# Cross-attention scores of the first token tile: all four heads computed ahead into the idle `hp` and `y` PSUM banks

A Trainium2 kernel in raw Bass, reviewed for correctness before it was run.

## The reference

~~~python
import math
import jax, jax.numpy as jnp
from jax import lax
import numpy as np
D_MODEL = 1024
BATCH = 1
SEQ = 256
DEPTH = 1
HEAD_DIM = 64
N_HEADS_MOBA = 8
N_HEADS_FOX = 8
MOBA_WIDTH = N_HEADS_MOBA * HEAD_DIM
FOX_WIDTH = N_HEADS_FOX * HEAD_DIM
MIX_WIDTH = MOBA_WIDTH + FOX_WIDTH
IN_WIDTH = 3 * MOBA_WIDTH + 3 * FOX_WIDTH + N_HEADS_FOX
MOBA_BLOCK = 256
MOBA_TOPK = 3
MOBA_QCHUNK = 64
FOX_QBLOCK = 128
N_BUCKETS = 32
MAX_DISTANCE = 128
N_MEM = 256
XATTN_HEADS = 4
XATTN_HEAD_DIM = D_MODEL // XATTN_HEADS
PEER_HEADS = 8
PEER_NKEYS = 128
PEER_N_EXPERTS = PEER_NKEYS * PEER_NKEYS
PEER_TOPK = 16
PEER_DKEY = 128
PEER_TOKEN_CHUNK = 128
EPS = 1e-6
NEG_INF = -1e30
kernel_name = "hymba_moba_fox_peer_layer"
def rmsnorm(x, g):
    xf = x.astype(jnp.float32)
    y = xf * lax.rsqrt(jnp.mean(xf * xf, axis=-1, keepdims=True) + EPS)
    return (y * g.astype(jnp.float32)).astype(x.dtype)
def t5_bucket(dist):
    max_exact = N_BUCKETS // 2
    d = jnp.maximum(dist, 0)
    df = jnp.maximum(d, 1).astype(jnp.float32)
    large = max_exact + (jnp.log(df / max_exact) / math.log(MAX_DISTANCE / max_exact)
                         * (N_BUCKETS - max_exact)).astype(jnp.int32)
    large = jnp.minimum(large, N_BUCKETS - 1)
    return jnp.where(d < max_exact, d, large)
def moba_attention(q, k, v, rel_bias):
    B, S, H, Dh = q.shape
    scale = Dh ** -0.5
    pad = (-S) % MOBA_BLOCK
    kp = jnp.pad(k, ((0, 0), (0, pad), (0, 0), (0, 0)))
    vp = jnp.pad(v, ((0, 0), (0, pad), (0, 0), (0, 0)))
    nblk = (S + pad) // MOBA_BLOCK
    kk = min(MOBA_TOPK, nblk)
    kh = kp.reshape(B, nblk, MOBA_BLOCK, H, Dh).transpose(0, 3, 1, 2, 4)
    vh = vp.reshape(B, nblk, MOBA_BLOCK, H, Dh).transpose(0, 3, 1, 2, 4)
    kmean = jnp.mean(kh.astype(jnp.float32), axis=3).astype(q.dtype)
    nq = S // MOBA_QCHUNK
    qc = q.reshape(B * nq, MOBA_QCHUNK, H, Dh)
    b_idx = jnp.repeat(jnp.arange(B, dtype=jnp.int32), nq)
    c_idx = jnp.tile(jnp.arange(nq, dtype=jnp.int32), B)
    head_ix = jnp.arange(H)
    offs = jnp.arange(MOBA_BLOCK, dtype=jnp.int32)
    blk = jnp.arange(nblk, dtype=jnp.int32)
    def one_chunk(args):
        qb, b, c = args
        kb, vb, km = kh[b], vh[b], kmean[b]
        t = c * MOBA_QCHUNK + jnp.arange(MOBA_QCHUNK, dtype=jnp.int32)
        i = (c * MOBA_QCHUNK) // MOBA_BLOCK
        bs = jnp.einsum('qhd,hnd->qhn', qb, km).astype(jnp.float32)
        bs = jnp.where(blk[None, None, :] < i, bs, NEG_INF)
        _, sel = lax.top_k(bs, kk)
        sel_valid = jnp.arange(kk)[None, None, :] < i
        ks = kb[head_ix[None, :, None], sel]
        vs = vb[head_ix[None, :, None], sel]
        s_sel = jnp.einsum('qhd,qhrld->qhrl', qb, ks).astype(jnp.float32) * scale
        kpos_sel = sel[..., None] * MOBA_BLOCK + offs
        bias_sel = rel_bias[t5_bucket(t[:, None, None, None] - kpos_sel),
                            head_ix[None, :, None, None]].astype(jnp.float32)
        s_sel = jnp.where(sel_valid[..., None], s_sel + bias_sel, NEG_INF)
        ko = lax.dynamic_index_in_dim(kb, i, axis=1, keepdims=False)
        vo = lax.dynamic_index_in_dim(vb, i, axis=1, keepdims=False)
        s_own = jnp.einsum('qhd,hld->qhl', qb, ko).astype(jnp.float32) * scale
        dist_own = t[:, None] - (i * MOBA_BLOCK + offs)[None, :]
        bias_own = rel_bias[t5_bucket(dist_own)].astype(jnp.float32).transpose(0, 2, 1)
        s_own = jnp.where((dist_own >= 0)[:, None, :], s_own + bias_own, NEG_INF)
        qn = qb.shape[0]
        logits = jnp.concatenate([s_sel.reshape(qn, H, kk * MOBA_BLOCK), s_own], axis=-1)
        p = jax.nn.softmax(logits, axis=-1).astype(v.dtype)
        p_sel = p[..., :kk * MOBA_BLOCK].reshape(qn, H, kk, MOBA_BLOCK)
        p_own = p[..., kk * MOBA_BLOCK:]
        return (jnp.einsum('qhrl,qhrld->qhd', p_sel, vs)
                + jnp.einsum('qhl,hld->qhd', p_own, vo))
    out = lax.map(one_chunk, (qc, b_idx, c_idx))
    return out.reshape(B, S, H, Dh)
def forgetting_attention(q, k, v, f_logit):
    B, S, H, Dh = q.shape
    scale = Dh ** -0.5
    c = jnp.cumsum(jax.nn.log_sigmoid(f_logit.astype(jnp.float32)), axis=1)
    cT = c.transpose(0, 2, 1)
    nqb = S // FOX_QBLOCK
    qb = q.reshape(B, nqb, FOX_QBLOCK, H, Dh).transpose(1, 0, 2, 3, 4)
    cb = c.reshape(B, nqb, FOX_QBLOCK, H).transpose(1, 0, 3, 2)
    kpos = jnp.arange(S, dtype=jnp.int32)
    def one_block(args):
        qq, cq, j = args
        s = jnp.einsum('bqhd,bkhd->bhqk', qq, k).astype(jnp.float32) * scale
        decay = cq[..., None] - cT[:, :, None, :]
        tpos = j * FOX_QBLOCK + jnp.arange(FOX_QBLOCK, dtype=jnp.int32)
        mask = kpos[None, :] <= tpos[:, None]
        s = jnp.where(mask, s + decay, NEG_INF)
        p = jax.nn.softmax(s, axis=-1).astype(v.dtype)
        return jnp.einsum('bhqk,bkhd->bqhd', p, v)
    out = lax.map(one_block, (qb, cb, jnp.arange(nqb, dtype=jnp.int32)))
    return out.transpose(1, 0, 2, 3, 4).reshape(B, S, H, Dh)
def hybrid_mixer(h, w_in, b_forget, rel_bias, g_moba_out, g_fox_out, w_out):
    B, S, _ = h.shape
    proj = h @ w_in
    cuts = np.cumsum([MOBA_WIDTH] * 3 + [FOX_WIDTH] * 3).tolist()
    qm, km, vm, qf, kf, vf, fl = jnp.split(proj, cuts, axis=-1)
    hd = lambda a, n: a.reshape(B, S, n, HEAD_DIM)
    o_a = moba_attention(hd(qm, N_HEADS_MOBA), hd(km, N_HEADS_MOBA), hd(vm, N_HEADS_MOBA), rel_bias)
    o_b = forgetting_attention(hd(qf, N_HEADS_FOX), hd(kf, N_HEADS_FOX), hd(vf, N_HEADS_FOX),
                               fl + b_forget)
    o = jnp.concatenate([rmsnorm(o_a.reshape(B, S, MOBA_WIDTH), g_moba_out),
                         rmsnorm(o_b.reshape(B, S, FOX_WIDTH), g_fox_out)], axis=-1)
    return o @ w_out
def memory_cross_attention(h, mem_n, w_q, w_k, w_v, w_o):
    B, S, _ = h.shape
    M = mem_n.shape[1]
    q = (h @ w_q).reshape(B, S, XATTN_HEADS, XATTN_HEAD_DIM)
    k = (mem_n @ w_k).reshape(B, M, XATTN_HEADS, XATTN_HEAD_DIM)
    v = (mem_n @ w_v).reshape(B, M, XATTN_HEADS, XATTN_HEAD_DIM)
    s = jnp.einsum('bshd,bmhd->bhsm', q, k).astype(jnp.float32) * XATTN_HEAD_DIM ** -0.5
    p = jax.nn.softmax(s, axis=-1).astype(v.dtype)
    o = jnp.einsum('bhsm,bmhd->bshd', p, v).reshape(B, S, D_MODEL)
    return o @ w_o
def peer_ffn(h, w_query, sub_keys_1, sub_keys_2, expert_down, expert_up):
    B, S, D = h.shape
    T = B * S
    hc = h.reshape(T // PEER_TOKEN_CHUNK, PEER_TOKEN_CHUNK, D)
    half = PEER_DKEY // 2
    def one_chunk(xc):
        C = xc.shape[0]
        qr = (xc @ w_query).reshape(C, PEER_HEADS, 2, half)
        s1 = jnp.einsum('chd,hnd->chn', qr[:, :, 0], sub_keys_1).astype(jnp.float32)
        s2 = jnp.einsum('chd,hnd->chn', qr[:, :, 1], sub_keys_2).astype(jnp.float32)
        v1, i1 = lax.top_k(s1, PEER_TOPK)
        v2, i2 = lax.top_k(s2, PEER_TOPK)
        cand = (v1[..., :, None] + v2[..., None, :]).reshape(C, PEER_HEADS, PEER_TOPK * PEER_TOPK)
        cand_idx = (i1[..., :, None] * PEER_NKEYS + i2[..., None, :]).reshape(
            C, PEER_HEADS, PEER_TOPK * PEER_TOPK)
        top_s, pos = lax.top_k(cand, PEER_TOPK)
        eidx = jnp.take_along_axis(cand_idx, pos, axis=-1)
        g = jax.nn.softmax(top_s, axis=-1)
        u = expert_down[eidx]
        a = jax.nn.gelu(jnp.einsum('cd,chkd->chk', xc, u).astype(jnp.float32), approximate=False)
        vv = expert_up[eidx]
        return jnp.einsum('chk,chkd->cd', (g * a).astype(vv.dtype), vv)
    return lax.map(one_chunk, hc).reshape(B, S, D)
def setup_inputs(seed: int = 0) -> dict:
    key = jax.random.key(seed)
    ks = jax.random.split(key, 24)
    nrm = lambda k, shape, s: jax.random.normal(k, shape, jnp.float32) * s
    gain = lambda k, shape: 1.0 + 0.01 * jax.random.normal(k, shape, jnp.float32)
    L = DEPTH
    return {
        "x": nrm(ks[0], (BATCH, SEQ, D_MODEL), 1.0),
        "mem": nrm(ks[1], (BATCH, N_MEM, D_MODEL), 1.0),
        "norm_mix": gain(ks[2], (L, D_MODEL)),
        "w_in": nrm(ks[3], (L, D_MODEL, IN_WIDTH), D_MODEL ** -0.5),
        "b_forget": 2.0 + 0.1 * jax.random.normal(ks[4], (L, N_HEADS_FOX), jnp.float32),
        "rel_bias": nrm(ks[5], (N_BUCKETS, N_HEADS_MOBA), 0.5),
        "g_moba_out": gain(ks[6], (L, MOBA_WIDTH)),
        "g_fox_out": gain(ks[7], (L, FOX_WIDTH)),
        "w_out": nrm(ks[8], (L, MIX_WIDTH, D_MODEL), MIX_WIDTH ** -0.5),
        "norm_xattn": gain(ks[9], (L, D_MODEL)),
        "norm_mem": gain(ks[10], (L, D_MODEL)),
        "w_xq": nrm(ks[11], (L, D_MODEL, D_MODEL), D_MODEL ** -0.5),
        "w_xk": nrm(ks[12], (L, D_MODEL, D_MODEL), D_MODEL ** -0.5),
        "w_xv": nrm(ks[13], (L, D_MODEL, D_MODEL), D_MODEL ** -0.5),
        "w_xo": nrm(ks[14], (L, D_MODEL, D_MODEL), D_MODEL ** -0.5),
        "norm_ffn": gain(ks[15], (L, D_MODEL)),
        "w_peer_query": nrm(ks[16], (L, D_MODEL, PEER_HEADS * PEER_DKEY), D_MODEL ** -0.5),
        "peer_subkeys_1": nrm(ks[17], (L, PEER_HEADS, PEER_NKEYS, PEER_DKEY // 2), (PEER_DKEY // 2) ** -0.5),
        "peer_subkeys_2": nrm(ks[18], (L, PEER_HEADS, PEER_NKEYS, PEER_DKEY // 2), (PEER_DKEY // 2) ** -0.5),
        "peer_expert_down": nrm(ks[19], (L, PEER_N_EXPERTS, D_MODEL), D_MODEL ** -0.5),
        "peer_expert_up": nrm(ks[20], (L, PEER_N_EXPERTS, D_MODEL), PEER_HEADS ** -0.5),
        "norm_final": gain(ks[21], (D_MODEL,)),
    }
def reference(x, mem, norm_mix, w_in, b_forget, rel_bias, g_moba_out, g_fox_out, w_out,
              norm_xattn, norm_mem, w_xq, w_xk, w_xv, w_xo, norm_ffn, w_peer_query,
              peer_subkeys_1, peer_subkeys_2, peer_expert_down, peer_expert_up, norm_final):
    for l in range(DEPTH):
        h = rmsnorm(x, norm_mix[l])
        x = x + hybrid_mixer(h, w_in[l], b_forget[l], rel_bias, g_moba_out[l], g_fox_out[l], w_out[l])
        h = rmsnorm(x, norm_xattn[l])
        mem_n = rmsnorm(mem, norm_mem[l])
        x = x + memory_cross_attention(h, mem_n, w_xq[l], w_xk[l], w_xv[l], w_xo[l])
        h = rmsnorm(x, norm_ffn[l])
        x = x + peer_ffn(h, w_peer_query[l], peer_subkeys_1[l], peer_subkeys_2[l],
                         peer_expert_down[l], peer_expert_up[l])
    return rmsnorm(x, norm_final)
_drawn_inputs = setup_inputs
def setup_inputs(seed=0):
    import zlib
    import numpy as np
    out = dict(_drawn_inputs(seed))
    spreads = {}
    factors = {'norm_mix': 3.129,
     'g_moba_out': 5.164,
     'g_fox_out': 5.415,
     'norm_xattn': 8.0,
     'norm_mem': 8.0,
     'norm_ffn': 35.944,
     'norm_final': 30.019}
    for name, (base, spread) in spreads.items():
        noise = np.random.default_rng([zlib.crc32(name.encode()), seed]).standard_normal(out[name].shape)
        drawn = base * np.exp(spread * noise) if base else spread * noise
        out[name] = __import__('jax').numpy.asarray(drawn.astype(out[name].dtype))
    for name, factor in factors.items():
        out[name] = (out[name] * factor).astype(out[name].dtype)
    return out
~~~

## The kernel before

This version passed the check below.

Parts that the change does not touch are left out, as marked.

~~~python
import math
from contextlib import ExitStack
import numpy as np
import concourse.bass as bass
from concourse import mybir
P = 128
D = 1024
SEQ = 256
T = SEQ // P
M = 256
KC = D // P
HD = 64
NH = 8
BLK = 512
XH_N, XHD = 4, 256
PH, PK = 8, 16
NKEY = 128
N_BUCKETS, MAX_DISTANCE = 32, 128
EPS = 1e-6
NEG = -1e30
W_SLOTS = 6
HC = BLK // 2
U = 2
DEPTH = 3
GPH = PK // U
GPT = PH * GPH
FDIST = 384
# ... lines 28 to 41 left out
def hybrid_layer(nc, A, out, bias_scratch):
    f32, i32, u32, f32r = mybir.dt.float32, mybir.dt.int32, mybir.dt.uint32, mybir.dt.float32r
    ALU, ACT, AX = mybir.AluOpType, mybir.ActivationFunctionType, mybir.AxisListType
# ... lines 45 to 50 left out
    BN = {key: n for n, key in enumerate(blocks)}
    halves = [(name, b, i) for name, b in blocks if name in ("w_xk", "w_xv", "w_in") for i in range(2)]
    HN = {key: q for q, key in enumerate(halves)}
# ... lines 54 to 64 left out
    def xheads(t):
        out = [("xS", t, 0), ("xS", t, 1)]
        for h in range(XH_N):
            out += [("xnorm", t, h), ("xPT", t, h)]
            if h + 2 < XH_N:
                out += [("xS", t, h + 2)]
            if h > 0:
                out += [("xO", t, h - 1)]
        return out + [("xO", t, XH_N - 1)]
    ROOT_AT = 14
    def half_job(q):
        name, b, i = halves[q]
        return {"w_xk": ("mK", b, i), "w_xv": ("mV", b, i), "w_in": ("winv" if i == 0 else "wina", b, i)}[name]
    def projections(lo, hi):
        out = []
        for q in range(lo, hi):
            out += [("split", q + 2, 0)] if q + 2 < len(halves) else []
            out += [half_job(q)]
        return out
    main = [("root_m", 0, 0), ("scale_m", 0, 0), ("root_m", 0, 1), ("scale_m", 0, 1), ("gains", 0, 0),
            ("memT", 0, 0), ("memT", 0, 1), ("memT", 1, 0), ("memT", 1, 1), ("m_parts", 0, 0),
            ("m_parts", 1, 0), ("split", 0, 0), ("split", 1, 0), ("bias", 0, 0), ("root_h", 0, 0), ("root_h", 1, 0),
            ("scale_h", 0, 0), ("scale_h", 1, 0), half_job(0)]
    main += [("hT", t, i) for t in range(T) for i in range(2)] + [("split", 2, 0)] + projections(1, 2)
    main += projections(2, 3) + [("h_parts", 0, 0), ("h_parts", 1, 0), ("f_parts", 0, 0)]
    main += projections(3, 8) + [("forget", 0, 0)]
    main += projections(8, 10) + [("fsum", 0, 0)] + projections(10, len(halves))
    main += heads(0, 0, 2 * NH) + [("o_out", 0, 0), ("o_out", 0, 1), ("o_root", 0, 0), ("o_root", 0, 1)]
    main += [("S", 1, 0), ("S", 1, 1), ("skT", 0, 0), ("skT", 0, 1), ("o_scale", 0, 0)] + heads(1, 0, NH)[2:]
    main += [("oT", 0, 0), ("oT", 0, 1), ("wout", 0, 0), ("wout", 0, 1)]
    fox = heads(1, NH, 2 * NH)
    main += fox[:ROOT_AT] + [("root_x", 0, 0)] + fox[ROOT_AT:ROOT_AT + 6] + [("scale_x", 0, 0)] + fox[ROOT_AT + 6:]
    main += [("o_out", 1, 0), ("o_out", 1, 1), ("o_root", 1, 0), ("o_root", 1, 1)]
    main += [("xT", 0, 0), ("xT", 0, 1), ("xq", 0, 0), ("xq", 0, 1), ("o_scale", 1, 0)]
    xh = xheads(0)
    main += xh[:2] + [("oT", 1, 0), ("oT", 1, 1)] + xh[2:]
    main += [("sqrt_table", 0, 0), ("xo", 0, 0), ("xo", 0, 1), ("root_p", 0, 0), ("wout", 1, 0), ("scale_p", 0, 0), ("y_start", 0, 0),
             ("pT", 0, 0), ("pT", 0, 1), ("start", 0, 0), ("wq_first", 0, 0), ("sc_first", 0, 0),
             ("sc_first", 0, 1), ("top", 0, 0), ("wout", 1, 1), ("wq", 0, 0), ("sc", 0, 0), ("sc", 0, 1)]
    slots = [(0, ("wq", 0, 1)), (3, ("sc", 0, 2)), (3, ("sc", 0, 3)),
             (5, ("root_x", 1, 0)), (6, ("scale_x", 1, 0)), (7, ("xT", 1, 0)), (7, ("xT", 1, 1)),
             (10, ("xq", 1, 0)), (13, ("xq", 1, 1))]
    for h in range(XH_N):
        slots += [(17 + 4 * h, ("xS", 1, h)), (20 + 4 * h, ("xnorm", 1, h)), (21 + 4 * h, ("xPT", 1, h)),
                  (24 + 4 * h, ("xO", 1, h))]
    slots += [(39, ("xo", 1, 0)), (42, ("xo", 1, 1)), (44, ("root_p", 1, 0)), (45, ("scale_p", 1, 0)),
              (46, ("pT", 1, 0)), (46, ("pT", 1, 1)), (49, ("wq", 1, 0)), (52, ("sc", 1, 0)), (52, ("sc", 1, 1)),
              (54, ("wq", 1, 1)), (57, ("sc", 1, 2)), (57, ("sc", 1, 3))]
    OWN = ("root_x", "scale_x", "xnorm", "root_p", "scale_p")
    LAG = 2
    def after_group(g, products):
        if products:
            own = [(at, i, st) for i, (at, st) in enumerate(slots) if at == g]
            own.sort(key=lambda e: (e[2][0] in ("xPT",), e[1]))
        else:
            own = [(at, i, st) for i, (at, st) in enumerate(slots)
                   if (at if st[0] in OWN else at + LAG) == g]
            own.sort(key=lambda e: (e[2][0] in ("xPT",), e[1]))
        return [st for _, _, st in own]
    def block_heads(t, b):
        return range(1 if t == 0 and b == 0 else 4 * b, 4 * b + 4)
    TOP_AT = {1: "keys", 2: "sums", 3: "experts"}
    ordered = main + [st for g in range(GPT) for st in after_group(g, True)]
    v_jobs = [st for st in ordered if st[0] in ("gains", "memT", "hT", "forget", "skT", "winv", "S", "oT", "wout",
                                                "xT", "xO", "xo", "pT")]
    a_jobs = [st for st in ordered if st[0] in ("bias", "mK", "mV", "wina", "PT", "xS", "xPT", "xq", "wq", "sc",
                                                "wq_first", "sc_first")]
    VN = {key: n for n, key in enumerate(v_jobs)}
    AN = {key: n for n, key in enumerate(a_jobs)}
    ctx = ExitStack()
    with ctx:
        def sb(name, shape, dt=f32):
            return ctx.enter_context(nc.sbuf_tensor(name, shape, dt))
        def pb(name, shape, dt=f32):
            return ctx.enter_context(nc.psum_tensor(name, shape, dt))
        def sem(name):
            return ctx.enter_context(nc.semaphore(name))
        first = ExitStack()
        with first:
            W_r, SPARE_r, QKVB_r, XH_r, SG_r = [
                first.enter_context(nc.sbuf_tensor(name + "_r", shape, f32r))
                for name, shape in (("weights", [P, W_SLOTS, KC * BLK]), ("spare", [P, 4, D]), ("qkvb", [P, 8, D]),
                                    ("x_and_h", [P, T, 2, D]), ("scaled_gffn", [P, 2, D]))]
        W = sb("weights", [P, W_SLOTS, KC * BLK])
        SPARE = sb("spare", [P, 4, D])
        QKVB = sb("qkvb", [P, 8, D])
        XH = sb("x_and_h", [P, T, 2, D])
        SG = sb("scaled_gffn", [P, 2, D])
        Q = QKVB[:, 0:2, :].rearrange("p t (c x) -> p t c x", c=KC)
        K = QKVB[:, 2:4, :].rearrange("p t (c x) -> p t c x", c=KC)
        V = QKVB[:, 4:6, :]
        B = QKVB[:, 6:8, :].rearrange("p a (h x) -> p (a h) x", h=4)
        X = [XH[:, t, 0, :] for t in range(T)]
        HTpage = [XH[:, t, 1, :] for t in range(T)]
        HT = [h.rearrange("p (c x) -> p c x", c=KC) for h in HTpage]
        KM = sb("mem_k", [P, KC, M])
        VM = sb("mem_v", [P, 2, D])
        XS = SG[:, 0, :]
        XQ = XS[:, :].rearrange("p (c x) -> p c x", c=KC)
        gffn = SG[:, 1, :]
        ident = sb("ident", [P, P])
        FM = sb("fox_mask", [P, SEQ])
        Ssb = sb("s_sb", [P, 2, SEQ])
        Pr = sb("probs", [P, 2, SEQ])
        PT = sb("probs_t", [P, 2, SEQ])
# ... lines 170 to 198 left out
        IDX = sb("expert_idx", [P, 3, PK])
        GATE = sb("gates", [P, 3, PK])
# ... lines 201 to 207 left out
        cand = Ssb[:, 0, :]
        sc = Ssb[:, 1, :].rearrange("p (a x) -> p a x", a=2)
        DN = [QKVB[:, i, :] for i in range(DEPTH * U)]
        UPB = [SPARE[:, i, :] for i in range(4)]
# ... lines 212 to 217 left out
        SALL = [XH[:, 0, :, :].rearrange("p a x -> p (a x)"), W[:, wslot("w_xq", 1), 0:2 * D]]
        QR = [XS[:, :].rearrange("p (h x) -> p h x", h=PH),
              W[:, wslot("w_xq", 0), 0:D].rearrange("p (h x) -> p h x", h=PH)]
        gfin = W[:, wslot("w_xo", 0), 0:D]
        sk_nat = gffn[:, :].rearrange("p (h x) -> p h x", h=PH)
        brow = Pr[0:NH, :, :].rearrange("p a x -> p (a x)")[:, 0:FDIST]
        onehot = Ssb[0:N_BUCKETS + 1, :, :].rearrange("p a x -> p (a x)")[:, 0:FDIST]
        YS = X
        WH_r = [SPARE_r[:, 2 * i:2 * i + 2, :].rearrange("p a x -> p (a x)").rearrange("p (k c) -> p k c", k=KC)
                for i in range(2)]
        HH_r = SG_r[:, :, :]
        H_whole, HL_r = XH[:, :, 1, :], XH_r[:, :, 1, :]
        MH_r = QKVB_r[:, 0:2, :]
        M_whole, ML_r = QKVB[:, 2:4, :], QKVB_r[:, 2:4, :]
        def half_block(q, of):
            wname, b, half = halves[q]
            return of[:, wslot(wname, b), :].rearrange("p (k c) -> p k c", k=KC)[:, :, half * HC:(half + 1) * HC]
        vb = [pb(f"v_bank{i}", [P, BLK]) for i in range(2)]
        ab = [pb(f"a_bank{i}", [P, BLK]) for i in range(2)]
        y = pb("y", [P, D])
        hp = pb("h_psum", [P, D])
        v_full, v_free = sem("v_full"), sem("v_free")
        a_full, a_free = sem("a_full"), sem("a_free")
        ld_x = [sem(f"ld_x{t}") for t in range(T)]
        ld_early = sem("ld_early")
        ld_mem = [sem(f"ld_mem{m}") for m in range(2)]
        ld_gain, ld_sk, ld_rel, ld_wf, ld_gffn, ld_gfin = (sem("ld_gain"), sem("ld_sk"), sem("ld_rel"),
                                                           sem("ld_wf"), sem("ld_gffn"), sem("ld_gfin"))
        w_full = [sem(f"w_full{i}") for i in range(W_SLOTS)]
        id_ready, fm_ready, rel_one, io_ready = sem("id_ready"), sem("fm_ready"), sem("rel_one"), sem("io_ready")
        pool_ch, eps_ready = sem("pool_ch"), sem("eps_ready")
        sum_done = sem("sum_done")
        sq_done = sem("sq_done")
        xs_done = sem("xs_done")
        brow_out, ld_bias = sem("brow_out"), sem("ld_bias")
        fz, fe, fe1, fl, nc_ready = sem("fz"), sem("fe"), sem("fe1"), sem("fl"), sem("nc_ready")
        high_ready, low_ready = sem("high_ready"), sem("low_ready")
        mh_ready, ml_ready, hh_ready, hl_ready = sem("mh_ready"), sem("ml_ready"), sem("hh_ready"), sem("hl_ready")
        p_ready, o_full = sem("p_ready"), sem("o_full")
        o_raw = sem("o_raw")
        xmax, xp = sem("xmax"), sem("xp")
        top_in, top_exp, idx_ready = sem("top_in"), sem("top_e"), sem("idx_ready")
        go_dn = [sem(f"go_dn{i}") for i in range(DEPTH)]
        go_up = [sem(f"go_up{i}") for i in range(DEPTH)]
        dn_in = [sem(f"dn_in{i}") for i in range(DEPTH * U)]
        up_in = [sem(f"up_in{i}") for i in range(DEPTH * U)]
        dot_done, gelu_done, diag_done, up_used = (sem("dot_done"), sem("gelu_done"), sem("diag_done"),
                                                   sem("up_used"))
        dve_ch = sem("dve_ch")
        w_done, hp_ready, top_ch = sem("w_done"), sem("hp_ready"), sem("top_ch")
        y_out, out_ready, out_done = sem("y_out"), sem("out_ready"), sem("out_done")
        roots = [st for st in ordered if st[0] in ("root_m", "root_h", "o_root", "root_x", "root_p")]
        roots += [("root_y", 0, 0), ("root_y", 1, 0)]
        SQ = {key: n + 1 for n, key in enumerate(roots)}
        scales = [st for st in main + [st for _, st in slots]
                  if st[0] in ("scale_m", "scale_h", "o_scale", "scale_x", "scale_p")]
        XN = {key: n + 1 for n, key in enumerate(scales)}
        SN = {key[1:]: n for n, key in enumerate(st for st in main if st[0] == "S")}
        def col(name, t, i):
            return {"root_m": i, "root_h": 2 + t, "o_root": 4 + 2 * t + i, "root_x": 8 + 2 * t,
                    "root_p": 9 + 2 * t, "root_y": 12 + t}[name]
        MEM = [Q[:, m, :, :].rearrange("p c x -> p (c x)") for m in range(2)]
        MEMT = [K[:, m, :, :] for m in range(2)]
# ... lines 281 to 286 left out
        def _(sp):
            def used_up(name, b):
                if name == "w_out":
                    return v_full, VN[("wout", 1, b)] + 1
                return a_full, AN[({"w_xk": "mK", "w_xv": "mV", "w_in": "wina"}[name], b, 1)] + 1
            def load_block(n):
                name, b = blocks[n]
# ... lines 294 to 312 left out
            for n in range(2, W_SLOTS):
                load_block(n)
            sp.wait_ge(a_free, AN[("bias", 0, 0)] + 1)
            sp.dma_start(bias_scratch, brow.unsqueeze(1).broadcast_to([NH, P, FDIST])).then_inc(brow_out, 16)
            load_block(W_SLOTS)
# ... lines 318 to 322 left out
            for n in range(W_SLOTS + 1, len(blocks)):
                if n == BN[("w_peer_query", 0)]:
                    sp.wait_ge(a_full, AN[("wina", 5, 1)] + 1)
                    sp.wait_ge(v_full, VN[("winv", 5, 0)] + 1)
                    sp.dma_start(wq_early, A["w_peer_query"][0].rearrange("(k p) c -> p k c", p=P)[:, :, 0:BLK])\
# ... lines 328 to 374 left out
        LOOP_LO, LOOP_HI = PH // 3, PH // 3 + (PH - 2) // 3
# ... lines 376 to 383 left out
        def _(act):
# ... lines 385 to 389 left out
            def root(key, src, junk, width):
                norm_n[0] += 1
                n = col(*key)
                nc.scalar.activation(junk, src, ACT.Square, accum_out=stat[:, n:n + 1]).then_inc(sum_done, 1)
                act.wait_ge(sum_done, norm_n[0])
                nc.scalar.activation(stat[:, n:n + 1], stat[:, n:n + 1], ACT.Sqrt, bias=eps[:, 0:1],
                                     scale=1.0 / width).then_inc(sq_done, 1)
            def job(key):
                act.wait_ge(a_full, AN[key] + 1)
                return ab[AN[key] % 2]
            def step(name, t, i):
                key = (name, t, i)
                if name == "top":
                    top_softmax(0)
                    act.wait_ge(idx_ready, 1)
                    for g in range(3):
                        stage_down(g)
                    act.wait_ge(a_full, AN[("wq", 0, 0)] + 1)
                    for g in range(2):
                        stage_up(g)
# ... lines 410 to 416 left out
                elif name == "bias":
                    src = job(key)
                    act.copy(brow, src[0:NH, 0:FDIST]).then_inc(a_free, 1)
                elif name == "mK":
                    src = job(key)
                    act.copy(KM[:, 4 * t + 2 * i:4 * t + 2 * i + 2, :],
                             src[:, :].rearrange("p (c x) -> p c x", c=2)).then_inc(a_free, 1)
                elif name == "mV":
                    src = job(key)
                    act.copy(VM[:, :, t * BLK + i * HC:t * BLK + (i + 1) * HC],
                             src[:, :].rearrange("p (m c) -> p m c", m=2)).then_inc(a_free, 1)
                elif name == "m_parts":
                    act.wait_ge(v_free, VN[("memT", t, 1)] + 1)
# ... lines 430 to 433 left out
                elif name == "split":
# ... lines 435 to 437 left out
                    if t >= 2:
                        used = half_job(t - 2)
                        act.wait_ge(v_full if used[0] == "winv" else a_full,
                                    (VN if used[0] == "winv" else AN)[used] + 1)
                    act.copy(WH_r[t % 2], half_block(t, W)).then_inc(high_ready, 1)
# ... lines 443 to 447 left out
                elif name == "fsum":
# ... lines 449 to 451 left out
                    nc.scalar.activation(small[:, 2, :], small[:, 2, :], ACT.Ln).then_inc(fl, 1)
                elif name == "wina":
                    src, b = job(key), t
                    if b in (2, 5):
                        act.copy(V[:, :, (b // 3) * BLK + HC:(b // 3 + 1) * BLK],
                                 src[:, :].rearrange("p (t c) -> p t c", t=T)).then_inc(a_free, 1)
                    else:
                        dst = (Q if b % 3 == 0 else K)[:, :, (b // 3) * 4 + 2:(b // 3) * 4 + 4, :]
                        act.mul(dst.rearrange("p t c x -> p c t x"),
                                src[:, :].rearrange("p (c t x) -> p c t x", c=2, t=2),
                                HD ** -0.5 if b % 3 == 0 else 1.0).then_inc(a_free, 1)
                elif name == "S":
                    n, nk = SN[(t, i)], (t + 1) * P
                    act.wait_ge(v_free, VN[key] + 1)
                    if n >= 2:
                        prev = [k for k, v in SN.items() if v == n - 2][0]
                        act.wait_ge(a_full, AN[("PT",) + prev] + 1)
                    nc.scalar.activation(Pr[:, n % 2, 0:nk], Ssb[:, n % 2, 0:nk], ACT.Exp,
                                         bias=nmx[:, n % 2:n % 2 + 1], scale=-1.0,
                                         accum_out=rsum[:, t, i:i + 1]).then_inc(p_ready, 1)
                elif name == "PT":
                    src, n, nk = job(key), SN[(t, i)], (t + 1) * P
                    act.copy(PT[:, n % 2, 0:nk], src[:, 0:nk]).then_inc(a_free, 1)
                elif name == "o_root":
                    act.wait_ge(o_raw, 2 * t + i + 1)
                    root(key, HTpage[t][:, i * BLK:(i + 1) * BLK], QKVB[:, t, i * BLK:(i + 1) * BLK], BLK)
                elif name == "root_x":
                    act.wait_ge(v_free, VN[("wout", t, 1)] + 1)
                    root(key, X[t], XS[:, :], D)
                elif name == "xq":
                    src = job(key)
                    act.mul(XQ[:, 4 * i:4 * i + 4, :], src[:, :].rearrange("p (c x) -> p c x", c=4),
                            XHD ** -0.5).then_inc(a_free, 1)
                elif name == "xS":
                    n = t * XH_N + i
                    src = job(key)
                    act.wait_ge(xmax, n + 1)
                    nc.scalar.activation(Pr[:, n % 2, :], src[:, 0:M], ACT.Exp, bias=nmx[:, n % 2:n % 2 + 1],
                                         accum_out=xsum[:, n % 2:n % 2 + 1]).then_inc(a_free, 1)
                elif name == "xPT":
                    src = job(key)
                    act.copy(PT[:, i % 2, :], src[:, 0:M]).then_inc(a_free, 1)
                elif name == "root_p":
                    act.wait_ge(v_free, VN[("xo", t, 1)] + 1)
                    root(key, X[t], XS[:, :], D)
                elif name in ("wq", "wq_first"):
                    src = job(key)
                    if t == 0:
                        act.wait_ge(hp_ready, 1)
                    hs = block_heads(t, i) if name == "wq" else range(1)
                    lo, hi = hs[0], hs[-1] + 1
                    act.copy(QR[t][:, lo:hi, :], src[:, (lo - 4 * i) * P:(hi - 4 * i) * P]
                             .rearrange("p (c x) -> p c x", x=P)).then_inc(a_free, 1)
                elif name in ("sc", "sc_first"):
                    src = job(key)
                    dst = SALL[t].rearrange("p (h s x) -> p h s x", s=2, x=NKEY)
                    b = i // 2
                    hs = block_heads(t, b) if name == "sc" else range(1)
                    lo, hi = hs[0], hs[-1] + 1
                    act.copy(dst[:, lo:hi, i % 2, :], src[:, (lo - 4 * b) * NKEY:(hi - 4 * b) * NKEY]
                             .rearrange("p (h x) -> p h x", x=NKEY)).then_inc(a_free, 1)
            def top_softmax(H):
                act.wait_ge(top_in, H + 1)
                nc.scalar.activation(texp[:], tv[:], ACT.Exp, bias=tneg[:, 0:1], accum_out=tsum[:, 0:1])\
                    .then_inc(top_exp, 1)
            def stage_down(rest):
# ... lines 518 to 562 left out
        def _(dve):
            chain = [0]
            def link(ins):
                ins.then_inc(dve_ch, 1)
                chain[0] += 1
                dve.wait_ge(dve_ch, chain[0])
            def job(key):
                dve.wait_ge(v_full, VN[key] + 1)
                return vb[VN[key] % 2]
# ... lines 572 to 582 left out
            def step(name, t, i):
# ... lines 584 to 586 left out
                elif name == "top":
                    dve.wait_ge(io_ready, 1)
                    dve.wait_ge(a_free, AN[("sc_first", 0, 1)] + 1)
                    for part in TOP_AT.values():
                        top_part(part, 0, 0, static_scores(0))
# ... lines 592 to 652 left out
                elif name == "S":
# ... lines 654 to 661 left out
                    nc.vector.tensor_tensor_reduce(out=Ssb[:, n % 2, 0:nk], in0=src[:, 0:nk], in1=add,
                                                   scale=-1.0, scalar=3e38, op0=ALU.add, op1=ALU.min,
                                                   accum_out=nmx[:, n % 2:n % 2 + 1]).then_inc(v_free, 1)
                elif name == "o_out":
                    if i == 0:
# ... lines 667 to 669 left out
                    nc.vector.tensor_tensor(
                        HTpage[t][:, i * BLK:(i + 1) * BLK].rearrange("p (h x) -> p h x", h=NH),
                        y[:, i * BLK:(i + 1) * BLK].rearrange("p (h x) -> p h x", h=NH),
                        rinv[:, t, i * NH:(i + 1) * NH].unsqueeze(2).broadcast_to([P, NH, HD]),
                        ALU.mult).then_inc(o_raw, 1)
                elif name == "o_scale":
                    for g in range(2):
                        r = rstd(("o_root", t, g))
                        part = HTpage[t][:, g * BLK:(g + 1) * BLK]
                        ins = nc.vector.tensor_scalar(part, part, r, None, ALU.mult)
                        if g == 0:
                            link(ins)
                        else:
                            ins.then_inc(xs_done, 1)
                elif name == "oT":
                    gained(key, i, HT[t], 8)
                elif name in ("wout", "xo"):
                    src = job(key)
                    part = X[t][:, i * BLK:(i + 1) * BLK]
                    nc.vector.tensor_tensor(part, src[:, :], part, ALU.add).then_inc(v_free, 1)
                elif name == "scale_x":
                    r = rstd(("root_x", t, 0))
                    nc.vector.tensor_scalar(XS[:, :], X[t], r, None, ALU.mult).then_inc(xs_done, 1)
                elif name == "xT":
                    gained(key, i, HT[t], 16)
                elif name == "xS":
                    n = t * XH_N + i
                    dve.wait_ge(a_full, AN[key] + 1)
                    nc.vector.tensor_reduce(nmx[:, n % 2:n % 2 + 1], ab[AN[key] % 2][:, 0:M], AX.X,
                                            ALU.max, negate=True).then_inc(xmax, 1)
                elif name == "xnorm":
                    n = t * XH_N + i
                    dve.wait_ge(a_free, AN[("xS", t, i)] + 1)
                    link(nc.vector.reciprocal(xinv[:, n % 2:n % 2 + 1], xsum[:, n % 2:n % 2 + 1]))
                    nc.vector.tensor_scalar(Pr[:, n % 2, :], Pr[:, n % 2, :], xinv[:, n % 2:n % 2 + 1], None,
                                            ALU.mult).then_inc(xp, 1)
                elif name == "xO":
                    src = job(key)
                    nc.vector.tensor_copy(XQ[:, 2 * i:2 * i + 2, :],
                                          src[:, 0:2 * P].rearrange("p (c x) -> p c x", c=2)).then_inc(v_free, 1)
                elif name == "scale_p":
                    r = rstd(("root_p", t, 0))
                    dve.wait_ge(ld_gffn, 16)
                    nc.vector.scalar_tensor_tensor(out=XS[:, :], in0=X[t], scalar=r, in1=gffn[:, :],
                                                   op0=ALU.mult, op1=ALU.mult).then_inc(xs_done, 1)
                elif name == "pT":
                    src = job(key)
                    nc.vector.tensor_copy(HT[t][:, 4 * i:4 * i + 4, :],
                                          src[:, :].rearrange("p (c x) -> p c x", c=4)).then_inc(v_free, 1)
            top_n = [0]
            def t_mark(ins):
# ... lines 721 to 725 left out
            def top_keys(scores):
                top_n[0] = 0
                after(t_mark(nc.vector.tensor_copy(sc[:, :, :].rearrange("p a x -> p (a x)"), scores)))
                for rnd in range(2):
                    lo = 8 * rnd
                    m = [t_mark(nc.vector.max(kv[:, s, lo:lo + 8], sc[:, s, :])) for s in range(2)]
                    for s in range(2):
                        after(m[s])
                        last = t_mark(nc.vector.max_index(ku[:, s, lo:lo + 8], kv[:, s, lo:lo + 8], sc[:, s, :]))
                    if rnd == 0:
                        for s in range(2):
                            last = t_mark(nc.vector.match_replace(sc[:, s, :], kv[:, s, 0:8], sc[:, s, :], -3e38))
                    after(last)
                t_mark(nc.vector.tensor_copy(kf[:, :, :], ku[:, :, :]))
# ... lines 740 to 797 left out
            def start_tile(t):
                nc.vector.tensor_copy(hp[:, :], XS[:, :]).then_inc(hp_ready, 1)
                dve.wait_ge(hp_ready, t + 1)
            def finish(t, rows):
# ... lines 802 to 808 left out
            for g in range(GPT):
                H = g // GPH
# ... lines 811 to 813 left out
                if g % GPH == 0 and H + 1 in scores_from:
                    dve.wait_ge(a_free, AN[scores_from[H + 1]] + 1)
                top_part(TOP_AT.get(g % GPH), H + 1, (H + 1) % 3, static_scores(H + 1))
            start_tile(1)
            dve.wait_ge(up_used, GPT)
            nc.vector.tensor_copy(YS[0], y[:, :]).then_inc(y_out, 1)
            finish(0, YS[0])
            dve.wait_ge(a_free, AN[("sc", 1, 3)] + 1)
            with dve.Fori(LOOP_LO, LOOP_HI) as m:
                for j in range(3):
# ... lines 824 to 834 left out
        def _(pe):
# ... lines 836 to 840 left out
            def a_job(key):
                n = AN[key]
                if n >= 2:
                    pe.wait_ge(a_free, n - 1)
                return ab[n % 2]
            def weights(name, b):
# ... lines 847 to 849 left out
            def transposes(key, rows, half):
# ... lines 851 to 854 left out
                ins.then_inc(v_full, 1)
            def product(bank, lo, n, lhs, rhs, chunks=KC):
                for k in range(chunks):
                    ins = nc.tensor.matmul(bank[:, lo:lo + n], lhs(k), rhs(k), start=(k == 0), stop=(k == chunks - 1))
# ... lines 859 to 884 left out
            def step(name, t, i):
# ... lines 886 to 900 left out
                elif name == "bias":
                    pe.wait_ge(ld_rel, 32)
                    bank = a_job(key)
                    nc.tensor.matmul(bank[0:NH, 0:FDIST], relb[:, :], onehot, start=True, stop=True)\
                        .then_inc(a_full, 1)
                elif name == "mK":
                    pe.wait_ge(ml_ready, 2)
                    half_product(a_job(key), HN[("w_xk", t, i)], mem_high, mem_low, False).then_inc(a_full, 1)
                elif name == "mV":
                    half_product(a_job(key), HN[("w_xv", t, i)], mem_high, mem_low, True).then_inc(a_full, 1)
                elif name == "forget":
                    pe.wait_ge(hl_ready, T + 1)
# ... lines 913 to 919 left out
                elif name == "S":
                    if SN[(t, i)] == 0:
                        pe.wait_ge(a_free, AN[("wina", 5, 1)] + 1)
                        pe.wait_ge(v_free, VN[("winv", 5, 0)] + 1)
                        pe.wait_ge(nc_ready, 1)
# ... lines 925 to 933 left out
                elif name == "PT":
# ... lines 935 to 937 left out
                    for j in range(t + 1):
                        ins = nc.tensor.transpose(bank[:, j * P:(j + 1) * P], Pr[:, n % 2, j * P:(j + 1) * P],
                                                  ident[:, :])
                    ins.then_inc(a_full, 1)
                elif name == "O":
                    n = SN[(t, i)]
                    pe.wait_ge(a_free, AN[("PT", t, i)] + 1)
                    if t and i % NH == 0:
                        pe.wait_ge(o_raw, 2 * (t - 1) + i // NH + 1)
                    for j in range(t + 1):
                        ins = nc.tensor.matmul(y[:, i * HD:(i + 1) * HD], PT[:, n % 2, j * P:(j + 1) * P],
                                               V[:, j, i * HD:(i + 1) * HD], start=(j == 0), stop=(j == t))
                    if i % NH == NH - 1:
                        ins.then_inc(o_full, 1)
                elif name == "oT":
                    pe.wait_ge(xs_done, XN[("o_scale", t, 0)])
                    transposes(key, HTpage[t], i)
                elif name == "wout":
                    w = weights("w_out", i)
                    pe.wait_ge(v_free, VN[("oT", t, 1)] + 1)
                    bank = v_job(key)
                    product(bank, 0, BLK, lambda k: HT[t][:, k, :], lambda k: w[:, k, :]).then_inc(v_full, 1)
                elif name == "xT":
                    pe.wait_ge(xs_done, XN[("scale_x", t, 0)])
                    transposes(key, XS, i)
                elif name == "xq":
                    w = weights("w_xq", i)
                    pe.wait_ge(v_free, VN[("xT", t, 1)] + 1)
                    bank = a_job(key)
                    for c in range(4):
                        ins = product(bank, c * P, P, lambda k: w[:, k, c * P:(c + 1) * P], lambda k: HT[t][:, k, :])
                    ins.then_inc(a_full, 1)
                elif name == "xS":
                    pe.wait_ge(a_free, AN[("xq", t, 1)] + 1)
                    bank = a_job(key)
                    product(bank, 0, M, lambda j: XQ[:, 2 * i + j, :], lambda j: KM[:, 2 * i + j, :], 2)\
                        .then_inc(a_full, 1)
                elif name == "xPT":
                    n = t * XH_N + i
                    pe.wait_ge(xp, n + 1)
                    bank = a_job(key)
                    for j in range(2):
                        ins = nc.tensor.transpose(bank[:, j * P:(j + 1) * P], Pr[:, n % 2, j * P:(j + 1) * P],
                                                  ident[:, :])
                    ins.then_inc(a_full, 1)
                elif name == "xO":
                    pe.wait_ge(a_free, AN[("xPT", t, i)] + 1)
                    bank = v_job(key)
                    for c in range(2):
                        cc = i * XHD + c * P
                        ins = product(bank, c * P, P, lambda j: VM[:, j, cc:cc + P],
                                      lambda j: PT[:, i % 2, j * P:(j + 1) * P], 2)
                    ins.then_inc(v_full, 1)
                elif name == "xo":
                    w = weights("w_xo", i)
                    pe.wait_ge(v_free, VN[("xO", t, XH_N - 1)] + 1)
                    bank = v_job(key)
                    product(bank, 0, BLK, lambda k: XQ[:, k, :], lambda k: w[:, k, :]).then_inc(v_full, 1)
                elif name == "pT":
                    pe.wait_ge(xs_done, XN[("scale_p", t, 0)])
                    transposes(key, XS, i)
                elif name == "y_start":
                    pe.wait_ge(v_free, VN[("xo", t, 1)] + 1)
                    y_start(t)
                elif name in ("wq", "wq_first"):
                    if t == 0 and i == 0:
                        w = wq_early
                        pe.wait_ge(ld_early, 16)
# ... lines 1006 to 1009 left out
                    for h in block_heads(t, i) if name == "wq" else range(1):
                        c = h - 4 * i
                        ins = product(bank, c * P, P, lambda k: w[:, k, c * P:(c + 1) * P], lambda k: HT[t][:, k, :])
                    ins.then_inc(a_full, 1)
                elif name in ("sc", "sc_first"):
                    quad, lo = i // 2, (i % 2) * HD
                    pe.wait_ge(a_free, AN[("wq" if name == "sc" else "wq_first", t, quad)] + 1)
                    bank = a_job(key)
                    for h in block_heads(t, quad) if name == "sc" else range(1):
                        hh = h - 4 * quad
                        ins = nc.tensor.matmul(bank[:, hh * NKEY:(hh + 1) * NKEY], QR[t][lo:lo + HD, h, :],
                                               skT[lo:lo + HD, h, :], start=True, stop=True)
                    ins.then_inc(a_full, 1)
            def y_start(t):
                for b in range(2):
# ... lines 1025 to 1050 left out
INPUTS = ["x", "mem", "norm_mix", "w_in", "b_forget", "rel_bias", "g_moba_out", "g_fox_out", "w_out", "norm_xattn",
          "norm_mem", "w_xq", "w_xk", "w_xv", "w_xo", "norm_ffn", "w_peer_query", "peer_subkeys_1",
          "peer_subkeys_2", "peer_expert_down", "peer_expert_up", "norm_final"]
def kernel(**inputs):
# ... lines 1055 to 1061 left out
    for key, a in arrays.items():
        aps[key[3:]] = nc.dram_tensor(key, a.shape, mybir.dt.from_np(a.dtype), kind="ExternalInput").ap()
    out = nc.dram_tensor("out", (1, SEQ, D), mybir.dt.float32, kind="ExternalOutput").ap()
    bias_scratch = nc.dram_tensor("bias_scratch", (NH, P, FDIST), mybir.dt.float32).ap()
# ... lines 1066 to 1069 left out
~~~

## The change

For token tile 0, the tensor engine computes the cross-attention scores of all four heads in one run, right after the queries are ready, instead of interleaving them with the probability transposes through the two shared `a_bank` banks. The four score tiles go to the two banks of `hp` and the two banks of `y`, which lie idle between the mixer's output and the expert stage. Two new semaphores, `early_full` and `early_exp`, replace `a_full` and `a_free` for these scores, and the job numbering leaves them out. Tile 1 keeps the old path, because `hp` and `y` are then in use.

~~~diff
--- before.py
+++ after.py
@@ -96,9 +96,9 @@
     main += fox[:ROOT_AT] + [("root_x", 0, 0)] + fox[ROOT_AT:ROOT_AT + 6] + [("scale_x", 0, 0)] + fox[ROOT_AT + 6:]
     main += [("o_out", 1, 0), ("o_out", 1, 1), ("o_root", 1, 0), ("o_root", 1, 1)]
     main += [("xT", 0, 0), ("xT", 0, 1), ("xq", 0, 0), ("xq", 0, 1), ("o_scale", 1, 0)]
     xh = xheads(0)
-    main += xh[:2] + [("oT", 1, 0), ("oT", 1, 1)] + xh[2:]
+    main += [("xS_early", 0, h) for h in range(XH_N)] + xh[:2] + [("oT", 1, 0), ("oT", 1, 1)] + xh[2:]
     main += [("sqrt_table", 0, 0), ("xo", 0, 0), ("xo", 0, 1), ("root_p", 0, 0), ("wout", 1, 0), ("scale_p", 0, 0), ("y_start", 0, 0),
              ("pT", 0, 0), ("pT", 0, 1), ("start", 0, 0), ("wq_first", 0, 0), ("sc_first", 0, 0),
              ("sc_first", 0, 1), ("top", 0, 0), ("wout", 1, 1), ("wq", 0, 0), ("sc", 0, 0), ("sc", 0, 1)]
     slots = [(0, ("wq", 0, 1)), (3, ("sc", 0, 2)), (3, ("sc", 0, 3)),
@@ -126,9 +126,9 @@
     TOP_AT = {1: "keys", 2: "sums", 3: "experts"}
     ordered = main + [st for g in range(GPT) for st in after_group(g, True)]
     v_jobs = [st for st in ordered if st[0] in ("gains", "memT", "hT", "forget", "skT", "winv", "S", "oT", "wout",
                                                 "xT", "xO", "xo", "pT")]
-    a_jobs = [st for st in ordered if st[0] in ("bias", "mK", "mV", "wina", "PT", "xS", "xPT", "xq", "wq", "sc",
+    a_jobs = [st for st in ordered if st[:2] != ("xS", 0) and st[0] in ("bias", "mK", "mV", "wina", "PT", "xS", "xPT", "xq", "wq", "sc",
                                                 "wq_first", "sc_first")]
     VN = {key: n for n, key in enumerate(v_jobs)}
     AN = {key: n for n, key in enumerate(a_jobs)}
     ctx = ExitStack()
@@ -235,8 +235,9 @@
         vb = [pb(f"v_bank{i}", [P, BLK]) for i in range(2)]
         ab = [pb(f"a_bank{i}", [P, BLK]) for i in range(2)]
         y = pb("y", [P, D])
         hp = pb("h_psum", [P, D])
+        early_bank = [of[:, b * BLK:b * BLK + M] for of in (hp, y) for b in range(2)]
         v_full, v_free = sem("v_full"), sem("v_free")
         a_full, a_free = sem("a_full"), sem("a_free")
         ld_x = [sem(f"ld_x{t}") for t in range(T)]
         ld_early = sem("ld_early")
@@ -255,8 +256,9 @@
         mh_ready, ml_ready, hh_ready, hl_ready = sem("mh_ready"), sem("ml_ready"), sem("hh_ready"), sem("hl_ready")
         p_ready, o_full = sem("p_ready"), sem("o_full")
         o_raw = sem("o_raw")
         xmax, xp = sem("xmax"), sem("xp")
+        early_full, early_exp = sem("early_full"), sem("early_exp")
         top_in, top_exp, idx_ready = sem("top_in"), sem("top_e"), sem("idx_ready")
         go_dn = [sem(f"go_dn{i}") for i in range(DEPTH)]
         go_up = [sem(f"go_up{i}") for i in range(DEPTH)]
         dn_in = [sem(f"dn_in{i}") for i in range(DEPTH * U)]
@@ -483,12 +485,12 @@
                     act.mul(XQ[:, 4 * i:4 * i + 4, :], src[:, :].rearrange("p (c x) -> p c x", c=4),
                             XHD ** -0.5).then_inc(a_free, 1)
                 elif name == "xS":
                     n = t * XH_N + i
-                    src = job(key)
+                    src, freed = (early_bank[i], early_exp) if t == 0 else (job(key), a_free)
                     act.wait_ge(xmax, n + 1)
                     nc.scalar.activation(Pr[:, n % 2, :], src[:, 0:M], ACT.Exp, bias=nmx[:, n % 2:n % 2 + 1],
-                                         accum_out=xsum[:, n % 2:n % 2 + 1]).then_inc(a_free, 1)
+                                         accum_out=xsum[:, n % 2:n % 2 + 1]).then_inc(freed, 1)
                 elif name == "xPT":
                     src = job(key)
                     act.copy(PT[:, i % 2, :], src[:, 0:M]).then_inc(a_free, 1)
                 elif name == "root_p":
@@ -693,14 +695,19 @@
                 elif name == "xT":
                     gained(key, i, HT[t], 16)
                 elif name == "xS":
                     n = t * XH_N + i
-                    dve.wait_ge(a_full, AN[key] + 1)
-                    nc.vector.tensor_reduce(nmx[:, n % 2:n % 2 + 1], ab[AN[key] % 2][:, 0:M], AX.X,
+                    if t == 0:
+                        dve.wait_ge(early_full, i + 1)
+                        src = early_bank[i]
+                    else:
+                        dve.wait_ge(a_full, AN[key] + 1)
+                        src = ab[AN[key] % 2][:, 0:M]
+                    nc.vector.tensor_reduce(nmx[:, n % 2:n % 2 + 1], src, AX.X,
                                             ALU.max, negate=True).then_inc(xmax, 1)
                 elif name == "xnorm":
                     n = t * XH_N + i
-                    dve.wait_ge(a_free, AN[("xS", t, i)] + 1)
+                    dve.wait_ge(*((early_exp, i + 1) if t == 0 else (a_free, AN[("xS", t, i)] + 1)))
                     link(nc.vector.reciprocal(xinv[:, n % 2:n % 2 + 1], xsum[:, n % 2:n % 2 + 1]))
                     nc.vector.tensor_scalar(Pr[:, n % 2, :], Pr[:, n % 2, :], xinv[:, n % 2:n % 2 + 1], None,
                                             ALU.mult).then_inc(xp, 1)
                 elif name == "xO":
@@ -966,9 +973,14 @@
                     bank = a_job(key)
                     for c in range(4):
                         ins = product(bank, c * P, P, lambda k: w[:, k, c * P:(c + 1) * P], lambda k: HT[t][:, k, :])
                     ins.then_inc(a_full, 1)
-                elif name == "xS":
+                elif name == "xS_early":
+                    pe.wait_ge(a_free, AN[("xq", t, 1)] + 1)
+                    pe.wait_ge(o_raw, 2 * T)
+                    product(early_bank[i], 0, M, lambda j: XQ[:, 2 * i + j, :], lambda j: KM[:, 2 * i + j, :], 2)\
+                        .then_inc(early_full, 1)
+                elif name == "xS" and t > 0:
                     pe.wait_ge(a_free, AN[("xq", t, 1)] + 1)
                     bank = a_job(key)
                     product(bank, 0, M, lambda j: XQ[:, 2 * i + j, :], lambda j: KM[:, 2 * i + j, :], 2)\
                         .then_inc(a_full, 1)
~~~

## The check

The check is the build for the chip, then a run in the instruction-level simulator with its race detector on. The run must end, and the outputs must be finite and agree with the reference within bounds. The ways it can end:

A. it passes
B. a data race: two accesses to the same memory (SBUF, PSUM or DRAM) that nothing orders, a PSUM bank conflict among them
C. a semaphore race: a wait that different increments can meet, or an increment or clear that is not ordered with a wait and can change what the wait sees
D. deadlock or hang: instructions wait on each other for ever, whether the build finds the cycle, the simulator stops, or the run times out
E. NaN or inf turns up in an output or on the way
F. wrong values: finite, but they differ from the reference by more than the check allows
G. a read of memory that was never written or still holds another tile's data, or an access out of bounds
H. the build refuses the kernel: no space, an operand or instruction that the hardware rules do not allow, or a check of the builder such as low-precision accumulation
I. the chip stops the program with an error

## The review, before the run

**`y` banks, reuse after the mixer.** The O matmuls of tile 1 fill `y`, and DVE reads it in `o_out`, with one `o_raw` increment per half. Two tiles of two halves give 4, and PE now holds at `pe.wait_ge(o_raw, 2 * T)`, which is 4. Both reads are therefore over before heads 2 and 3 land in `y`.

**`y` banks, release.** `y_start` writes `y` next, after `VN[("xo", 0, 1)]`. Before that, PE passed `xp >= 4` for `xPT` of head 3. DVE raises that only after `early_exp >= 4`, which is after the last exp has read `y`. The chain is transitive but complete.

**`hp` banks.** The next visible writer is `nc.vector.tensor_copy(hp[:, :], XS[:, :])` in `start_tile`. DVE has waited on `early_exp` for every head by then. Any earlier use of `hp` by ACT or DVE lies behind PE's waits on `xq(0,1)` and on `o_raw`. PE use would be in program order.

**Bank geometry.** Each tensor is 1024 fp32 wide, which is two 2 KiB banks. The slices start at 0 and 512 and are 256 wide, so the four heads get four separate banks. The Trainium skill's PSUM page makes bank and quadrant the unit of collision. Within one bank the order is PE, `early_full`, DVE reduce, `xmax`, ACT exp. Work that overlaps touches different banks.

**Dropped ACT wait.** ACT no longer waits on PE directly for these scores. It waits on `xmax >= n + 1`, which DVE raises after its own `early_full >= i + 1`. This covers the read.

**`Pr[:, n % 2]`, two slots for four heads.** The old `a_full` wait of head 2 also proved that `xPT` 0 had finished reading `Pr` slot 0. ACT's own order now supplies this: step `xPT` 0 waits on its `a_full` before step `xS` 2 runs. The same holds for heads 1 and 3. At entry, the earlier `PT` steps on ACT have already waited for PE's last reads.

**`nmx` and `xsum`, two slots.** DVE runs `xnorm` 0 (`early_exp >= 1`) before the reduce of head 2 overwrites `nmx` slot 0. Likewise `xnorm` 1 precedes head 3. `xsum` slot 0 is rewritten by exp 2, after `xPT` 0, hence after the reciprocal that preceded `xp`.

**`PT` slots.** PE still runs `xO` 0 before `xPT` 2, so the `a_full` of `xPT` 2 still protects slot 0.

**`XQ`.** ACT writes it in `xq`, and PE waits for `AN[("xq", 0, 1)] + 1`. `xO` overwrites it only after all four early products, in PE order.

**Job counts.** Each `("xS", 0, h)` loses its place in `a_jobs`, its `a_full` increment and its `a_free` increment together. Later indices fall by 4, so bank parity is kept. `xPT` 0 and 1 follow `xq` 0 and 1 in the numbering, and `a_job` waits for those to be freed.

**Stale keys.** A leftover `AN[("xS", 0, …)]` would raise a KeyError. The visible uses in ACT, DVE and PE are all guarded by `t`. Omitted lines could hold another, but the waits shown there concern weights and tables.

**Dispatch.** `xS_early` matches only the PE branch. On PE, `xS` with `t == 0` matches nothing, which the step chains allow.

**Deadlock.** PE's `o_raw` wait needs only DVE steps whose inputs PE has already issued. All four products then run without further waits. ACT's exp 2 needs DVE's reduce 2, which needs exp 0. There is no cycle.

**Flags and numerics.** Each product opens and closes its own group. By the Trainium skill's PSUM page, a starting matmul clears the bits of its bank, and no group is open in `y` or `hp` here. The arithmetic is unchanged.

Least trust goes to the lifetime of `hp` and `y`, because some of their users are not shown, `y_start`'s body among them.

A 91%, B 4%, C 1%, D 1%, E 0.5%, F 1%, G 0.5%, H 1%, I 0%.

Forecast: A

## The result

The version passed the check.

## An earlier try

An earlier version of this change failed with a data race:

~~~text
PsumBankConflict: PSUM bank conflict (core 0): DVE READ(h_psum) and the earlier PE WRITE(h_psum) both use PSUM bank 6, partitions 0-31, and nothing orders them: the earlier instruction is PE instruction #1270 and engine DVE is only synchronized with PE instructions through #1268. Two engines may not access one 2048-byte PSUM bank within the same 32-partition quadrant at the same time, reads included and whether or not their bytes overlap (here partitions 0-127 on PE and 0-127 on DVE): the bank is one single-ported RAM per partition and the hardware does not arbitrate. On trn2 the NEFF runs to completion and NRT reports TRAINIUM_NC_ERROR_TYPE_PSUM_COLLISION (NRT_EXEC_COMPLETED_WITH_ERR, code 1004), a colliding read can return corrupted data and a colliding Activation or DVE write is mostly dropped; measured for every pairing of a PE write, an Activation read or write and a DVE read or write in one block, clean across quadrants and across banks. Order the two with a semaphore wait, or put them on different banks. (neuron-cc's scheduler fences such pairs, in a pass concourse does not run; Tile serializes the accesses to each PSUM bank.)
[cut]
~~~

From that version to this one:

~~~diff
--- before.py
+++ after.py
@@ -230,18 +230,19 @@
         MH_r = QKVB_r[:, 0:2, :]
         M_whole, ML_r = QKVB[:, 2:4, :], QKVB_r[:, 2:4, :]
         def half_block(q, of):
             wname, b, half = halves[q]
             return of[:, wslot(wname, b), :].rearrange("p (k c) -> p k c", k=KC)[:, :, half * HC:(half + 1) * HC]
         vb = [pb(f"v_bank{i}", [P, BLK]) for i in range(2)]
         ab = [pb(f"a_bank{i}", [P, BLK]) for i in range(2)]
         y = pb("y", [P, D])
         hp = pb("h_psum", [P, D])
+        early_bank = [of[:, b * BLK:b * BLK + M] for of in (hp, y) for b in range(2)]
         v_full, v_free = sem("v_full"), sem("v_free")
         a_full, a_free = sem("a_full"), sem("a_free")
         ld_x = [sem(f"ld_x{t}") for t in range(T)]
         ld_early = sem("ld_early")
         ld_mem = [sem(f"ld_mem{m}") for m in range(2)]
         ld_gain, ld_sk, ld_rel, ld_wf, ld_gffn, ld_gfin = (sem("ld_gain"), sem("ld_sk"), sem("ld_rel"),
                                                            sem("ld_wf"), sem("ld_gffn"), sem("ld_gfin"))
         w_full = [sem(f"w_full{i}") for i in range(W_SLOTS)]
         id_ready, fm_ready, rel_one, io_ready = sem("id_ready"), sem("fm_ready"), sem("rel_one"), sem("io_ready")
@@ -479,19 +480,19 @@
                 elif name == "root_x":
                     act.wait_ge(v_free, VN[("wout", t, 1)] + 1)
                     root(key, X[t], XS[:, :], D)
                 elif name == "xq":
                     src = job(key)
                     act.mul(XQ[:, 4 * i:4 * i + 4, :], src[:, :].rearrange("p (c x) -> p c x", c=4),
                             XHD ** -0.5).then_inc(a_free, 1)
                 elif name == "xS":
                     n = t * XH_N + i
-                    src, freed = (hp[:, i * M:(i + 1) * M], early_exp) if t == 0 else (job(key), a_free)
+                    src, freed = (early_bank[i], early_exp) if t == 0 else (job(key), a_free)
                     act.wait_ge(xmax, n + 1)
                     nc.scalar.activation(Pr[:, n % 2, :], src[:, 0:M], ACT.Exp, bias=nmx[:, n % 2:n % 2 + 1],
                                          accum_out=xsum[:, n % 2:n % 2 + 1]).then_inc(freed, 1)
                 elif name == "xPT":
                     src = job(key)
                     act.copy(PT[:, i % 2, :], src[:, 0:M]).then_inc(a_free, 1)
                 elif name == "root_p":
                     act.wait_ge(v_free, VN[("xo", t, 1)] + 1)
                     root(key, X[t], XS[:, :], D)
@@ -691,19 +692,19 @@
                 elif name == "scale_x":
                     r = rstd(("root_x", t, 0))
                     nc.vector.tensor_scalar(XS[:, :], X[t], r, None, ALU.mult).then_inc(xs_done, 1)
                 elif name == "xT":
                     gained(key, i, HT[t], 16)
                 elif name == "xS":
                     n = t * XH_N + i
                     if t == 0:
                         dve.wait_ge(early_full, i + 1)
-                        src = hp[:, i * M:(i + 1) * M]
+                        src = early_bank[i]
                     else:
                         dve.wait_ge(a_full, AN[key] + 1)
                         src = ab[AN[key] % 2][:, 0:M]
                     nc.vector.tensor_reduce(nmx[:, n % 2:n % 2 + 1], src, AX.X,
                                             ALU.max, negate=True).then_inc(xmax, 1)
                 elif name == "xnorm":
                     n = t * XH_N + i
                     dve.wait_ge(*((early_exp, i + 1) if t == 0 else (a_free, AN[("xS", t, i)] + 1)))
                     link(nc.vector.reciprocal(xinv[:, n % 2:n % 2 + 1], xsum[:, n % 2:n % 2 + 1]))
@@ -969,19 +970,20 @@
                 elif name == "xq":
                     w = weights("w_xq", i)
                     pe.wait_ge(v_free, VN[("xT", t, 1)] + 1)
                     bank = a_job(key)
                     for c in range(4):
                         ins = product(bank, c * P, P, lambda k: w[:, k, c * P:(c + 1) * P], lambda k: HT[t][:, k, :])
                     ins.then_inc(a_full, 1)
                 elif name == "xS_early":
                     pe.wait_ge(a_free, AN[("xq", t, 1)] + 1)
-                    product(hp, i * M, M, lambda j: XQ[:, 2 * i + j, :], lambda j: KM[:, 2 * i + j, :], 2)\
+                    pe.wait_ge(o_raw, 2 * T)
+                    product(early_bank[i], 0, M, lambda j: XQ[:, 2 * i + j, :], lambda j: KM[:, 2 * i + j, :], 2)\
                         .then_inc(early_full, 1)
                 elif name == "xS" and t > 0:
                     pe.wait_ge(a_free, AN[("xq", t, 1)] + 1)
                     bank = a_job(key)
                     product(bank, 0, M, lambda j: XQ[:, 2 * i + j, :], lambda j: KM[:, 2 * i + j, :], 2)\
                         .then_inc(a_full, 1)
                 elif name == "xPT":
                     n = t * XH_N + i
                     pe.wait_ge(xp, n + 1)
~~~

## Why

The deciding point is which PSUM bank each head's scores occupy, and the earlier try shows it. That version wrote `product(hp, i * M, M, ...)`, and `M` is 256. Heads 0 and 1 then sat at columns 0 to 255 and 256 to 511 of `hp`, which is one 2048-byte bank; heads 2 and 3 shared the other.

The tensor engine runs all four products without waiting for any reader. DVE starts on head 0 as soon as `dve.wait_ge(early_full, i + 1)` is met, so PE could still be writing head 1 into that bank. The tool reports this kind of pair: a DVE read of `h_psum` against a PE write of `h_psum`, bank 6, "and nothing orders them". PSUM is declared as two `v_bank`, two `a_bank`, `y`, then `hp`. If banks are given out in that order, bank 6 is the first half of `hp`, which fits.

Holding DVE back until all four products were done would probably not have cured that layout. DVE's reduce of head 1 comes before `xnorm` 0, so nothing orders it against ACT's exp of head 0, and both would read one bank. This variant was not run.

The passing version sets `early_bank = [of[:, b * BLK:b * BLK + M] for of in (hp, y) for b in range(2)]`. The offsets are 0 and 512 in two tensors, so each head has a bank to itself. Inside a bank the order is a chain: PE write, `early_full`, DVE reduce, `xmax`, ACT exp, `early_exp`. The engines overlap only on different heads, hence on different banks.

**Taking `y`.** The new layout also makes `y` a score buffer, which the earlier try did not. `pe.wait_ge(o_raw, 2 * T)` asks for 4. DVE's `o_out` raises `o_raw` once per half and tile, 2 × 2 = 4, so the last read of the mixer's output is over. The wait may be doubled elsewhere. ACT's `o_root` for tile 1 waits for the same count and precedes `xq` in `main`, and PE waits for `AN[("xq", t, 1)] + 1`. If ACT runs its steps in that order, the older wait already implies it. No run that uses `y` without the new wait is shown.

**Giving `hp` and `y` back.** DVE writes `hp` in `start_tile` only after its own waits on `early_exp` up to 4. PE reaches `y_start` after `xPT` 3, which needs `xp` 4, which follows `early_exp` 4.

**Two-slot buffers.** ACT step `xPT` 0 waits on its `a_full` before step `xS` 2 overwrites `Pr` slot 0 and `xsum` slot 0. DVE's `xnorm` 0 waits for `early_exp` 1 before the reduce of head 2 overwrites `nmx` slot 0. Hoisting the exps above the transposes would break the first of these; that was not run.

**Job numbering.** The filter `st[:2] != ("xS", 0)` removes the four jobs from the numbering, and the edited PE and ACT steps drop both their increments. Had PE's increments gone but the numbers stayed, `a_full` waits after the four jobs would have asked for four too many.

The evidence does not settle what the omitted lines contribute, the body of `y_start` among them.

## On a chip

The Trainium skill's PSUM page says the hardware does not arbitrate between two engines on one bank and quadrant, so safety on a chip rests on the semaphore chain and on the four separate banks that the code sets up. No chip run is shown, and neither is any timing that says whether computing the scores ahead saves time.

## The review in hindsight

The review was right. The step that decided it was the bank geometry: "The slices start at 0 and 512 and are 256 wide, so the four heads get four separate banks", followed by "Work that overlaps touches different banks." This is the point on which the earlier try failed, and it was worked out in bank units rather than in byte ranges.

The return of `y` was also traced through `xp` and `early_exp` instead of being assumed.

One statement is loose: "Later indices fall by 4, so bank parity is kept." That holds for the jobs after the block and for `xPT` 2 and 3. By the order in `xheads`, `xPT` 0 falls by 2 and `xPT` 1 by 3, so `xPT` 1 does change its bank. This is harmless because PE takes `ab[n % 2]` and ACT takes `ab[AN[key] % 2]` from the same table, and `a_job` still waits until job `n - 2` is freed. That shared derivation is the better reason.

The review also left open that a stale `AN[("xS", 0, …)]` might sit in an omitted line. The pass closes this, since such a lookup would have raised a KeyError while the kernel was built.

## What to carry to other kernels

When one engine is allowed to run several PSUM results ahead of their readers, lay the results out by 2 KiB bank, not by column. Two disjoint column halves of one bank, on the same partitions, still conflict once the writer of the second can overlap the reader of the first; the tool message above counts reads by two engines as well. When buffers are borrowed for this, find the wait that ends the last use before and the wait that holds back the first use after.
